# A change to a kernel

A Trainium2 kernel in raw Bass. Each change is traced through the code before it is run; then its result is given, and at the end why.

## The inputs

From the reference program:

~~~python
D_MODEL = 1024
BATCH = 1
SEQ = 512
DEPTH = 2
GRID_W = 64
CTX_LEN = 256
HEAD_DIM = 64
NA_HEADS = 4
NA_WIN_R = 8
NA_WIN_C = 16
ML_HEADS = 4
ML_CONV = 3
ML_CHUNK = 128
MLA_HEADS = 8
MLA_NOPE = 64
MLA_ROPE = 32
MLA_V = 64
Q_LORA = 384
KV_LORA = 256
NA_W = NA_HEADS * HEAD_DIM
ML_W = ML_HEADS * HEAD_DIM
MLA_W = MLA_HEADS * MLA_V
D_MIX = NA_W + ML_W + MLA_W
D_FF = -(-8 * D_MODEL // (3 * 256)) * 256
ROPE_BASE = 10000.0
EPS = 1e-6
Q_BLOCK = 128
NA_SCALE = HEAD_DIM ** -0.5
MLA_SCALE = (MLA_NOPE + MLA_ROPE) ** -0.5
IN_SPLITS = (NA_W, NA_W, NA_W, ML_W, ML_W, ML_W, ML_W, 4 * ML_HEADS, Q_LORA, KV_LORA, MLA_ROPE)
IN_OFFSETS = tuple(sum(IN_SPLITS[:i + 1]) for i in range(len(IN_SPLITS) - 1))
D_IN = sum(IN_SPLITS)
kernel_name = 'hybrid_na_mlstm_mla_dit_block'
_drawn_inputs = setup_inputs
def setup_inputs(seed: int = 0) -> dict:
    key = jax.random.key(seed)
    ks = jax.random.split(key, 24)
    D = D_MODEL
    def nrm(k, shape, s):
        return jax.random.normal(k, shape, jnp.float32) * s
    lin = jnp.linspace(3.0, 6.0, ML_HEADS, dtype=jnp.float32)
    zer = jnp.zeros((ML_HEADS,), jnp.float32)
    gate_base = jnp.concatenate([zer, lin, zer, lin])[None, :]
    return {
        'x': nrm(ks[0], (BATCH, SEQ, D), 1.0),
        'c': nrm(ks[1], (BATCH, D), 1.0),
        'ctx': nrm(ks[2], (BATCH, CTX_LEN, D), 1.0),
        'c_ctx': nrm(ks[3], (D,), 1.0),
        'w_mod': nrm(ks[4], (DEPTH, D, 6 * D), 0.5 * D ** -0.5),
        'b_mod': nrm(ks[5], (DEPTH, 6 * D), 0.02),
        'g_mix': 1.0 + nrm(ks[6], (DEPTH, D), 0.05),
        'g_ffn': 1.0 + nrm(ks[7], (DEPTH, D), 0.05),
        'w_in': nrm(ks[8], (DEPTH, D, D_IN), D ** -0.5),
        'b_gate': gate_base + nrm(ks[9], (DEPTH, 4 * ML_HEADS), 0.1),
        'na_qk_gain': 1.0 + nrm(ks[10], (DEPTH, 2, HEAD_DIM), 0.05),
        'na_rpb': nrm(ks[11], (DEPTH, NA_HEADS, 2 * NA_WIN_R - 1, 2 * NA_WIN_C - 1), 0.2),
        'ml_conv_w': nrm(ks[12], (DEPTH, ML_CONV, 2 * ML_W), ML_CONV ** -0.5),
        'ml_conv_b': nrm(ks[13], (DEPTH, 2 * ML_W), 0.02),
        'ml_head_gain': 1.0 + nrm(ks[14], (DEPTH, ML_HEADS, HEAD_DIM), 0.05),
        'mla_gq': 1.0 + nrm(ks[15], (DEPTH, Q_LORA), 0.05),
        'mla_gkv': 1.0 + nrm(ks[16], (DEPTH, KV_LORA), 0.05),
        'w_uq': nrm(ks[17], (DEPTH, Q_LORA, MLA_HEADS * (MLA_NOPE + MLA_ROPE)), Q_LORA ** -0.5),
        'w_ukv': nrm(ks[18], (DEPTH, KV_LORA, MLA_HEADS * (MLA_NOPE + MLA_V)), KV_LORA ** -0.5),
        'mla_qk_gain': 1.0 + nrm(ks[19], (DEPTH, 2, MLA_NOPE + MLA_ROPE), 0.05),
        'w_out': nrm(ks[20], (DEPTH, D_MIX, D), D_MIX ** -0.5),
        'w_ffn_in': nrm(ks[21], (DEPTH, D, 2 * D_FF), D ** -0.5),
        'w_ffn_out': nrm(ks[22], (DEPTH, D_FF, D), D_FF ** -0.5),
    }
def setup_inputs(seed=0):
    import zlib
    import numpy as np
    out = dict(_drawn_inputs(seed))
    spreads = {}
    factors = {'g_mix': 6.633,
     'na_qk_gain': 8.0,
     'na_rpb': 8.0,
     'ml_conv_b': 36.826,
     'ml_head_gain': 8.0,
     'mla_gq': 8.0,
     'mla_gkv': 8.0,
     'mla_qk_gain': 8.0}
    for name, (base, spread) in spreads.items():
        noise = np.random.default_rng([zlib.crc32(name.encode()), seed]).standard_normal(out[name].shape)
        drawn = base * np.exp(spread * noise) if base else spread * noise
        out[name] = __import__('jax').numpy.asarray(drawn.astype(out[name].dtype))
    for name, factor in factors.items():
        out[name] = (out[name] * factor).astype(out[name].dtype)
    return out
~~~

## The kernel

This version passes the check below. Parts that the changes do not touch are left out, as marked.

~~~python
import concourse.bass as bass
from concourse import mybir
from contextlib import ExitStack
import numpy as np
D_MODEL, SEQ, CTX_LEN, DEPTH = 1024, 512, 256, 2
TOK = CTX_LEN + SEQ
GRID_W, HEAD_DIM = 64, 64
NA_HEADS, NA_WIN_R, NA_WIN_C = 4, 8, 16
ML_HEADS, ML_CHUNK = 4, 128
MLA_HEADS, NOPE, ROPE, V_DIM = 8, 64, 32, 64
QK_DIM = NOPE + ROPE
Q_LORA, KV_LORA = 384, 256
# ... lines 13 to 15 left out
P = 128
KT = D_MODEL // P
TT = TOK // P
CT = CTX_LEN // P
NG = 4 * ML_HEADS
NDR = 2 * NA_WIN_R - 1
NDC = 2 * NA_WIN_C - 1
NEG = -1.0e30
# ... lines 24 to 30 stand in the diff
FF_IN, FF_OUT = [], []
_u = FF0
for _n in FF_GROUPS:
    FF_IN.append(_u)
    FF_OUT.append(_u + 2 * _n)
    _u += 2 * _n + KT
UNITS = _u
RAW = 4
MODU = 12
MODC = 2 * MODU
# ... lines 41 to 47 stand in the diff
C_CONV = 70
C_HG = 86
C_CQ, C_CKV = 88, 91
C_MQ, C_MK = 93, 94
# ... lines 52 to 56 left out
def build(nc, x_t, c_t, w_mod, w_stream, cols, rpb, c_f32, c_rope, c_gate, c_dir, out):
    fp32, fp32r, bf16 = mybir.dt.float32, mybir.dt.float32r, mybir.dt.bfloat16
    ALU, ACT, AX = mybir.AluOpType, mybir.ActivationFunctionType, mybir.AxisListType
    es = ExitStack()
    with es:
        def sb(name, shape, dt=fp32, stack=es):
            return stack.enter_context(nc.sbuf_tensor(name, shape, dt))
        def sem(name):
            return es.enter_context(nc.semaphore(name))
        xres = sb("xres", [P, KT, TOK])
        hhi = sb("hhi", [P, KT, TOK], fp32r)
        hlo = sb("hlo", [P, KT, TOK], fp32r)
# ... lines 69 to 71 left out
        consts = sb("consts", [P, 3 * P + 256 + 64 + 2])
        ident = consts[:, 0:P]
        ones = consts[:, P:2 * P]
        ones2 = consts[:, 2 * P:3 * P]
        band = consts[:, 3 * P:3 * P + 256]
# ... lines 77 to 82 stand in the diff
        amix = sb("amix", [P, DEPTH, 2, KT, 2])
        cin = sb("cin", [P, KT, 2])
        csil = sb("csil", [P, KT, 32])
        eps = sb("eps", [P, 1])
        stat = sb("stat", [P, 2, 8])
        psum = es.enter_context(nc.psum_tensor("psum", [P, 8 * 512], fp32))
        def bank(n):
            return psum[:, 512 * n:512 * n + 512]
# ... lines 91 to 126 left out
        def ma_scope(a):
            d = dict(cqhi=a("cqhi", [P, 3, TOK], fp32r), cqlo=a("cqlo", [P, 3, TOK], fp32r),
                     ckhi=a("ckhi", [P, 2, TOK], fp32r), cklo=a("cklo", [P, 2, TOK], fp32r),
                     kr=a("krraw", [P, TOK]), sqk=a("masqk", [P, TOK]), sqq=a("masqq", [P, TOK]),
# ... lines 131 to 137 stand in the diff
                     rec=a("marec", [P, TOK]), of=a("maof", [P, TOK]))
            return d
        def ff_scope(a):
            return dict(uhi=a("uhi", [P, 8, TOK], fp32r), ulo=a("ulo", [P, 8, TOK], fp32r),
                        sa=a("ffsa", [P, 2, TOK]), uf=a("ffuf", [P, 2, TOK]))
        RNG, NRM, NA, ML, MA, FF = (scope(f) for f in (ring_scope, norm_scope, na_scope, ml_scope, ma_scope, ff_scope))
        mrow = RNG["row"]
        dirm = mrow[:, 0:2 * P]
        xin = [sem(f"xin{k}") for k in range(KT)]
# ... lines 147 to 152 left out
        w_used = sem("w_used")
# ... lines 154 to 165 left out
        out_done = sem("out_done")
        sq2, rs2 = sem("head_squares"), sem("head_rsqrt")
        bias_ps, bias_ev, o_ps = sem("bias_ps"), sem("bias_ev"), sem("o_ps")
        ml_t, ml_a, ml_d = sem("ml_tensor"), sem("ml_scalar"), sem("ml_vector")
        ma_t, ma_a, ma_d = sem("ma_tensor"), sem("ma_scalar"), sem("ma_vector")
        bank_full = [sem(f"bank_full{i}") for i in range(4)]
        bank_free = [sem(f"bank_free{i}") for i in range(4)]
        k_proj, q_proj, k_sq, q_sq = sem("k_projected"), sem("q_projected"), sem("k_squares"), sem("q_squares")
        k_r, q_r, k_t, q_t = sem("k_rsqrt"), sem("q_rsqrt"), sem("k_scaled"), sem("q_scaled")
# ... lines 175 to 180 stand in the diff
            for g, n in enumerate(FF_GROUPS):
                if j < at + n:
                    return FF_IN[g] - FF0 + 2 * (j - at)
# ... lines 184 to 188 left out
        def u0(l, off):
            return l * UNITS + off
# ... lines 191 to 194 left out
        def ranges(full):
            return [(CTX_LEN, TOK), (0, CTX_LEN)] if full else [(CTX_LEN, TOK)]
# ... lines 197 to 241 left out
        def lat_x(l, h, i):
            return TT * (MLA_HEADS * l + h) + i + 1
        def lat_back(l, h, i, n):
            at = lat_steps(l) * h + i - n
            return (at // lat_steps(l), at % lat_steps(l)) if at >= 0 else None
        def ring_order():
            order = []
            for l in range(DEPTH):
                full, n = l < DEPTH - 1, lat_steps(l)
                for h in range(-2, MLA_HEADS + 1):
                    now, nxt, nxt2 = 0 <= h < MLA_HEADS, 0 <= h + 1 < MLA_HEADS, 0 <= h + 2 < MLA_HEADS
# ... lines 253 to 282 stand in the diff
        Q_PS = psum[:, 512 * 3:512 * 3 + TOK]
        AV_BANK = 7
        XQ, CQ = slice(0, SEQ), slice(SEQ, TOK)
        def o_rows(h):
            return slice(64 * (h % 2), 64 * (h % 2) + 64), slice(64 - 64 * (h % 2), 128 - 64 * (h % 2))
# ... lines 288 to 290 left out
        def v_pairs(x):
            return x[:, 2:8, :].rearrange("p k t -> p (k t)").rearrange("p (j t n) -> p j t n", j=MLA_HEADS // 2, t=TT)
# ... lines 293 to 365 left out
        def _(act):
            A = nc.scalar.activation
            chain, hi_next, nph, smalls = [0], [0], [0], [0]
            def seq(ins):
                chain[0] += 1
                ins.then_inc(act_chain, 1)
                act.wait_ge(act_chain, chain[0])
# ... lines 373 to 378 left out
            def his(upto):
                while hi_next[0] < min(upto, DEPTH * UNITS):
                    hi(hi_next[0], hi_next[0], first=hi_next[0] < 2)
                    hi_next[0] += 1
            def barrier(next_unit):
                his(next_unit + 2)
                nph[0] += 1
                act.drain().then_inc(act_phase, 1)
                act.wait_ge(pe_phase, nph[0])
                act.wait_ge(dve_phase, nph[0])
# ... lines 389 to 571 left out
            def latent_act(l, full):
                n, scale = lat_steps(l), QK_DIM ** -0.5
                G = lambda h: MLA_HEADS * l + h
                qw = TOK if full else SEQ
                rk, rq = MA["r"][:, 0, :], MA["r"][:, 1, :]
                def filled(*name):
                    at = RINGS[(l,) + name]
                    act.wait_ge(bank_full[at % 4], at // 4 + 1)
                    return bank(RING_BANKS[at % 4]), at % 4
                def probs(h, i):
# ... lines 582 to 586 left out
                    back = lat_back(l, h, i, 3)
# ... lines 588 to 593 left out
                    A(MA["phi"][:, s % 3, :], src, ACT.Exp, scale=scale).then_inc(bank_free[b], 1)
                def v_hi(t):
                    src, b = filled("v", t)
                    v = src.rearrange("p (j a n) -> p j a n", j=MLA_HEADS // 2, a=2)
                    A(v_heads(hhi, t, 0), v[:, :, 0, :], ACT.Copy)
                    A(v_heads(hhi, t, 1), v[:, :, 1, :], ACT.Copy).then_inc(ma_v, 1)
                def k_square(h):
# ... lines 601 to 607 stand in the diff
                        act.wait_ge(k_lo, G(h))
                    for x, (c0, c1) in enumerate(((CTX_LEN, TOK), (0, CTX_LEN))):
                        src, b = filled("sumk", h, x)
                        A(rk[:, c0:c1], src[:, 0:c1 - c0], ACT.Ln, bias=eps[:, 0:1], scale=1.0 / QK_DIM).then_inc(bank_free[b], 1)
                    act.wait_ge(bank_free[b], RINGS[l, "sumk", h, 1] // 4 + 1)
                    A(rk, rk, ACT.Exp, scale=-0.5).then_inc(k_r, 1)
                def q_rsqrt(h):
                    if G(h):
                        act.wait_ge(q_lo, G(h))
                    for x, cs in enumerate((XQ, CQ) if full else (XQ,)):
                        src, b = filled("sumq", h, x)
                        A(rq[:, cs], src[:, 0:cs.stop - cs.start], ACT.Ln, bias=eps[:, 0:1],
                          scale=1.0 / QK_DIM).then_inc(bank_free[b], 1)
                    act.wait_ge(bank_free[b], RINGS[l, "sumq", h, 1 if full else 0] // 4 + 1)
                    A(rq[:, 0:qw], rq[:, 0:qw], ACT.Exp, scale=-0.5).then_inc(q_r, 1)
                def k_round(h):
                    act.wait_ge(k_t, G(h) + 1)
                    A(MA["khi"][0:96, h % 2, :], rk[0:96, :], ACT.Copy).then_inc(k_hi, 1)
                def q_round(h):
                    act.wait_ge(q_t, G(h) + 1)
                    A(MA["qhi"][0:96, h % 2, 0:qw], rq[0:96, 0:qw], ACT.Copy).then_inc(q_hi, 1)
# ... lines 629 to 688 stand in the diff
                                row(h + 1, 1)
            def ff_act(l, full):
                q0 = 0 if full else CTX_LEN
# ... lines 692 to 711 left out
            for l in range(DEPTH):
# ... lines 713 to 715 left out
                barrier(u0(l, NA_QK))
                for pr in range(2):
                    na_pair(l, pr, full)
                    barrier(u0(l, NA_QK) + 2 * pr + 2)
                    att_act(NA, l, "na", (2 * pr, 2 * pr + 1), 1.0)
                    barrier(u0(l, NA_QK) + 2 * pr + 2)
                his(u0(l, ML_G))
                barrier(u0(l, ML_G))
                ml_act(l, full)
# ... lines 725 to 731 stand in the diff
                his(u0(l, FF0) + 2)
                ff_act(l, full)
                barrier(u0(l + 1, 0))
        @block.tensor
        def _(pe):
            mm = nc.tensor.matmul
            nph, nfill = [0], [0]
            def barrier():
                nph[0] += 1
                pe.drain().then_inc(pe_phase, 1)
                pe.wait_ge(act_phase, nph[0])
                pe.wait_ge(dve_phase, nph[0])
            def mm3(dst, ah, al, bh, bl, first, last):
                mm(dst, ah, bh, start=first, stop=False)
                mm(dst, ah, bl, start=False, stop=False)
                return mm(dst, al, bh, start=False, stop=last)
            def unit(u):
                pe.wait_ge(lo_done, u + 1)
                return whi[:, u % 2, :], wlo[:, u % 2, :]
            def feature_unit(u, pair, rr, srch=None, srcl=None, m=P, nk=KT, at=0, done=True, tiles=None, last=None):
                srch, srcl = (hhi, hlo) if srch is None else (srch, srcl)
                wh, wl = whi[:, u % 2, :], wlo[:, u % 2, :]
# ... lines 754 to 818 left out
            def na_inputs(l):
                ua, ub = u0(l, NA_V), u0(l, NA_V) + 1
                (ah, al), (bh, bl) = unit(ua), unit(ub)
                for k in range(KT):
                    pe.wait_ge(h_lo, 16 * l + k + 1)
                    wh, wl = (ah, al) if k < 4 else (bh, bl)
# ... lines 825 to 875 left out
                def inverse(h, s, b, blk, qt, nk):
                    pe.wait_ge(s_rs, s + 1)
                    if b >= 2:
                        pe.wait_ge(o_lo, b - 1)
                    mm(bank(6 + b % 2)[:, 256 + P * qt:256 + P * qt + P], ones, S["dg"][:, s % 2, :],
                       start=True, stop=True).then_inc(inv_ps, 1)
# ... lines 882 to 1048 left out
            def latent_pe(l, full):
                n = lat_steps(l)
                G = lambda h: MLA_HEADS * l + h
# ... lines 1052 to 1058 left out
                def scores(h, i):
# ... lines 1060 to 1070 left out
                    else:
                        at = RINGS[l, "row", h, 1]
                        pe.wait_ge(bank_free[at % 4], at // 4 + 1)
                        for k in range(CT):
                            ks = slice(P * k, P * k + P)
                            ins = mm3(dst[:, CTX_LEN * k:CTX_LEN * k + CTX_LEN], kh[:, ks], kl[:, ks],
                                      qh[:, CQ], ql[:, CQ], True, True)
                    ins.then_inc(bank_full[b], 1)
                def values(h, i):
# ... lines 1080 to 1087 stand in the diff
                        dst, b = fill("avc", h)
                        for k in range(CT):
                            cs = slice(CTX_LEN * k, CTX_LEN * k + CTX_LEN)
                            ins = mm3(dst[:, 0:CTX_LEN], v_ones(hhi, h, k), v_ones(hlo, h, k), MA["phi"][:, s % 3, cs],
                                      MA["plo"][:, s % 3, cs], k == 0, k == CT - 1)
                        ins.then_inc(bank_full[b], 1)
                def v_tile(t):
                    wh, wl = unit(u0(l, MA_V))
                    dst, b = fill("v", t)
                    for k in range(2):
                        ts, c = slice(P * t, P * t + P), slice(512 * k, 512 * k + 512)
                        mm(dst, MA["ckhi"][:, k, ts], wh[:, c], start=k == 0, stop=False)
# ... lines 1100 to 1119 stand in the diff
                        cs = XQ if r0 else CQ
                        if r0 == 0:
                            pe.wait_ge(k_sq, G(h) + 1)
                        for k in range(3):
# ... lines 1124 to 1132 stand in the diff
                        dst, b = fill("sumk", h, x)
                        mm(dst[:, 0:r1 - r0], ones[0:96, :], MA["sqk"][0:96, r0:r1], start=True, stop=True).then_inc(bank_full[b], 1)
                def q_sums(h):
                    pe.wait_ge(q_sq, G(h) + 1)
                    for x, cs in enumerate((XQ, CQ) if full else (XQ,)):
                        dst, b = fill("sumq", h, x)
                        mm(dst[:, 0:cs.stop - cs.start], ones[0:96, :], MA["sqq"][0:96, cs], start=True, stop=True)\
                            .then_inc(bank_full[b], 1)
                def max_scores(h, t):
                    dst, b = fill("max", h, t)
                    mm(dst, MA["qhi"][0:96, h % 2, P * t:P * t + P], MA["khi"][0:96, h % 2, CTX_LEN:TOK],
                       start=True, stop=True).then_inc(bank_full[b], 1)
                def max_context(h, pair):
                    if pair == 0:
                        pe.wait_ge(k_hi, G(h) + 1)
                        pe.wait_ge(q_hi, G(h) + 1)
                    dst, b = fill("ctx", h, pair)
                    for x in range(2):
                        t = 2 * pair + x
                        ins = mm(dst[:, CTX_LEN * x:CTX_LEN * x + CTX_LEN], MA["qhi"][0:96, h % 2, P * t:P * t + P],
                                 MA["khi"][0:96, h % 2, 0:CTX_LEN], start=True, stop=True)
# ... lines 1154 to 1196 stand in the diff
            def ff_in_unit(u, par, ab, full, tiles=None):
                wh, wl = unit(u)
                dst = ff_psum(par, ab, full)
# ... lines 1200 to 1268 left out
        def _(dve):
            V = nc.vector
            chain, nph, taken = [0], [0], [0]
            def seq(ins):
                chain[0] += 1
                ins.then_inc(dve_chain, 1)
                dve.wait_ge(dve_chain, chain[0])
            def barrier():
                nph[0] += 1
                dve.drain().then_inc(dve_phase, 1)
                dve.wait_ge(pe_phase, nph[0])
                dve.wait_ge(act_phase, nph[0])
# ... lines 1281 to 1602 left out
            def latent_dve(l, full):
                n = lat_steps(l)
                G = lambda h: MLA_HEADS * l + h
                qw = TOK if full else SEQ
                rk, rq, mx = MA["r"][:, 0, :], MA["r"][:, 1, :], MA["mx"]
                def filled(*name):
                    at = RINGS[(l,) + name]
                    dve.wait_ge(bank_full[at % 4], at // 4 + 1)
                    return bank(RING_BANKS[at % 4]), at % 4
                def probs_lo(h, i):
                    s = lat_step(l, h, i)
                    at = RINGS[l, "st", h, i]
                    dve.wait_ge(bank_free[at % 4], at // 4 + 1)
                    V.tensor_tensor(MA["plo"][:, s % 3, :], MA["p"][:, s % 2, :], MA["phi"][:, s % 3, :],
                                    ALU.subtract).then_inc(p_lo, 1)
                def v_lo(t):
                    at = RINGS[l, "v", t]
                    dve.wait_ge(ma_v, TT * l + t + 1)
                    v = bank(RING_BANKS[at % 4]).rearrange("p (j a n) -> p j a n", j=MLA_HEADS // 2, a=2)
# ... lines 1622 to 1627 stand in the diff
                def q_scale(h):
                    dve.wait_ge(q_r, G(h) + 1)
                    seq(V.scalar_tensor_tensor(rq[:, 0:qw], Q_PS[:, 0:qw], lc[:, l, C_MQ:C_MQ + 1], rq[:, 0:qw], ALU.mult, ALU.mult))
                    rotate(rq[:, XQ]).then_inc(q_t, 1)
                def k_rest(h):
                    dve.wait_ge(k_hi, G(h) + 1)
                    V.tensor_tensor(MA["klo"][0:96, h % 2, :], rk[0:96, :], MA["khi"][0:96, h % 2, :], ALU.subtract).then_inc(k_lo, 1)
                def q_rest(h):
# ... lines 1636 to 1714 stand in the diff
                for g, n in enumerate(FF_GROUPS):
                    b, bo = u0(l, FF_IN[g]), u0(l, FF_OUT[g])
                    gj, gx = l * HG + j0, l * XPL + (3 + g) * KT
                    for j in range(j0, j0 + n):
                        uf, hi_, lo_ = FF["uf"][:, j % 2, q0:], FF["uhi"][:, j - j0, q0:], FF["ulo"][:, j - j0, q0:]
                        dve.wait_ge(ff_sa, l * HG + j + 1)
                        V.tensor_tensor(uf, FF["sa"][:, j % 2, q0:], ff_psum(j % 2, 1, full), ALU.mult).then_inc(ff_uf, 1)
# ... lines 1722 to 1736 left out
                    mod_mix(1, 1)
            V.memset(csil[:, :, :], 0.0).then_inc(csil_zero, 1)
            V.memset(eps[:, :], EPS).then_inc(ff_free, 2)
# ... lines 1740 to 1745 stand in the diff
            for l in range(DEPTH):
                full = l < DEPTH - 1
                norm_phase(l, 0, True)
                seq(V.drain())
                na_inputs(l)
                barrier()
# ... lines 1752 to 1770 left out
def weight_units(w_in, w_uq, w_ukv, w_out, w_ffn_in, w_ffn_out):
# ... lines 1772 to 1779 left out
    for l in range(DEPTH):
        def put(u, *parts):
            flat = np.concatenate([x.reshape(P, -1) for x in parts], axis=1)
            s[l, u, :, :flat.shape[1]] = flat
# ... lines 1784 to 1795 left out
        for at, n in ((0, 0), (64, 1), (32, 2), (96, 3)):
# ... lines 1797 to 1807 left out
        put(MA_KR, r)
        uq = rows(w_uq[l]).reshape(P, Q_LORA // P, MLA_HEADS, QK_DIM)
        uq = np.concatenate([uq, uq[..., NOPE + h2:], uq[..., NOPE:NOPE + h2]], axis=-1)
# ... lines 1811 to 1817 stand in the diff
            put(ML_OUT + j, wo[:, 2:4, 4 * j:4 * j + 4].transpose(0, 2, 1, 3))
        for j in range(4):
            put(MA_OUT + j, wo[:, 4:8, 2 * j:2 * j + 2].transpose(0, 2, 1, 3))
# ... lines 1821 to 1916 left out
def kernel(**inputs):
# ... lines 1918 to 1921 left out
    aps = [nc.dram_tensor(k, v.shape, mybir.dt.from_np(v.dtype), kind="ExternalInput").ap() for k, v in arrays.items()]
    aps.append(nc.dram_tensor("out", (P, KT, SEQ), mybir.dt.float32, kind="ExternalOutput").ap())
# ... lines 1924 to 1927 left out
~~~

## The check

Each version is built for the chip and then run in the instruction-level simulator with its race detector on. The run must end, and the outputs must be finite and agree with the reference within bounds. A version can fail by a data race, a semaphore race, a deadlock, NaN or inf, wrong values, a read of memory that it has not written, or a refusal by the build. The simulator fills memory that was never written with NaN and refuses most reads of bytes that still belong to an earlier tile.

## Change 1, to the kernel above

~~~diff
--- before.py
+++ after.py
@@ -24,7 +24,8 @@
 UW = 1024
 NA_V, NA_QK, NA_OUT = 0, 2, 6
 ML_G, ML_QK, ML_O, ML_V, ML_OUT = 8, 9, 13, 15, 17
-MA_CQ, MA_KR, MA_CKV, MA_V, MA_HEAD, MA_OUT = 19, 22, 23, 25, 26, 30
+MA_CQ, MA_KR, MA_CKV, MA_V, MA_OUT = 19, 22, 23, 26, 30
+MA_HEAD = (25, 27, 28, 29)
 FF0 = 34
 FF_GROUPS = (8, 8, 6)
 assert sum(FF_GROUPS) * P == D_FF
@@ -41,7 +42,7 @@
 MOD_HEAD = 8
 MOD_GATE = 12
 RING = 3
-RING_AT = 21344
+RING_AT = 21216
 C_GMIX, C_GFFN, C_BMOD = 0, 8, 16
 C_NAQ, C_NAK = 64, 66
 C_GI, C_GF, C_GM = 67, 68, 69
@@ -77,6 +78,7 @@
         colmask = consts[:, 3 * P + 256:3 * P + 320]
         msel = consts[:, 3 * P + 320:3 * P + 322]
         identb = sb("identb", [P, P], bf16)
+        identr = sb("identr", [P, P], fp32r)
         dirmask = sb("dirmask", [P, 2, P], bf16)
         lc = sb("lc", [P, DEPTH, NCOL])
         mods = sb("mods", [P, DEPTH, 48, 2])
@@ -131,7 +133,7 @@
                      r=a("mar", [P, 2, TOK]), tab=a("marope", [P, SEQ]), rt=a("mart", [P, SEQ]),
                      qhi=a("maqhi", [P, 2, TOK], fp32r), qlo=a("maqlo", [P, 2, TOK], fp32r),
                      khi=a("makhi", [P, 2, TOK], fp32r), klo=a("maklo", [P, 2, TOK], fp32r),
-                     mx=a("mamax", [P, 16]))
+                     mx=a("mamax", [P, 8]), mn=a("maneg", [P, 8], fp32r))
             with ExitStack() as s:
                 d.update(t=sb("mat", [P, TOK], fp32, s))
             d.update(p=a("map", [P, 2, 512]), phi=a("maphi", [P, 3, 512], fp32r), plo=a("maplo", [P, 3, 512], fp32r),
@@ -175,6 +177,7 @@
         k_hi, q_hi, k_lo, q_lo = sem("k_hi"), sem("q_hi"), sem("k_lo"), sem("q_lo")
         p_lo, av_x, col_max = sem("p_lo"), sem("values_x"), sem("col_max")
         o_rec, o_mul, o_hi, ma_v = sem("o_inverse"), sem("o_scaled"), sem("o_hi"), sem("v_hi")
+        oc_rec, oc_hi = sem("o_inverse_context"), sem("o_hi_context")
         HG = D_FF // P
         def FFU(j):
             at = 0
@@ -253,30 +256,29 @@
                     for i in range(n):
                         if now:
                             order.append((l, "st", h, i))
-                        if h == -2 and i < TT:
-                            order.append((l, "v", i))
-                        if nxt and i == 0:
-                            order += [(l, "sumq", h + 1, x) for x in range(2 if full else 1)]
-                        if nxt and i in (2, 3):
-                            order.append((l, "ctx", h + 1, i - 2))
-                        if nxt and i == 3:
-                            order.append((l, "max", h + 1, 0))
-                        if nxt and i == 4:
-                            order += [(l, "max", h + 1, 1), (l, "max", h + 1, 2)]
-                        if nxt and i == 5:
-                            order.append((l, "max", h + 1, 3))
-                            if full:
-                                order.append((l, "ctx", h + 1, 2))
-                        if nxt2 and i == 4:
-                            order += [(l, "sumk", h + 2, x) for x in range(2)]
+                        if i == 4 and nxt:
+                            order += [(l, "max", h + 1, 0), (l, "max", h + 1, 1)]
+                        if i == 5 and nxt:
+                            order += [(l, "max", h + 1, 2), (l, "max", h + 1, 3)]
+                        if i == 6 and nxt:
+                            order.append((l, "ctx", h + 1, 2))
                         back = lat_back(l, h, i, 2)
                         if back is not None and back[0] < MLA_HEADS and back[1] == TT:
                             order.append((l, "avc", back[0]))
-                        if nxt and i == n - 1:
+                        if i == 3 and nxt:
+                            order += [(l, "ctx", h + 1, 0), (l, "ctx", h + 1, 1)]
+                        if i == 4 and nxt2:
+                            order += [(l, "sumk", h + 2, x) for x in range(2)]
+                        if i == n - 1 and nxt2:
+                            order += [(l, "sumq", h + 2, x) for x in range(2 if full else 1)]
+                        if h == -1 and i < TT:
+                            order.append((l, "v", i))
+                        if i == n - 1 and nxt:
                             order += [(l, "row", h + 1, x) for x in range(2 if full else 1)]
             return {name: at for at, name in enumerate(order)}
-        def o_count(l, h, x):
-            return (2 * h if l < DEPTH - 1 else MLA_HEADS * (DEPTH - 1) * 2 + h) + x
+        def c_done(l, h):
+            at = RINGS[l, "avc", h]
+            return bank_free[at % 4], at // 4 + 1
         RINGS = ring_order()
         RING_BANKS = (0, 1, 2, 6)
         K_PS = psum[:, 512 * 4 + 256:512 * 6]
@@ -601,7 +603,10 @@
                     act.wait_ge(k_proj, G(h) + 1)
                     A(MA["sqk"][0:64, :], K_PS[0:64, :], ACT.Square).then_inc(k_sq, 1)
                 def q_square(h):
-                    act.wait_ge(q_proj, G(h) + 1)
+                    if h % 2:
+                        act.wait_ge(w_used, u0(l, MA_HEAD[h // 2]) + 1)
+                    else:
+                        act.wait_ge(q_proj, G(h) // 2 + 1)
                     A(MA["sqq"][0:96, 0:qw], Q_PS[0:96, 0:qw], ACT.Square).then_inc(q_sq, 1)
                 def k_rsqrt(h):
                     if G(h):
@@ -629,60 +634,58 @@
                 def row(h, x):
                     src, b = filled("row", h, x)
                     cs = (XQ, CQ)[x]
-                    A(MA["qhi"][96:97, h % 2, cs], src[96:97, 0:cs.stop - cs.start], ACT.Copy, scale=-1.0).then_inc(bank_free[b], 1)
-                def inverse(h, x):
+                    A(MA["qhi"][96:97, h % 2, cs], src[0:1, 0:cs.stop - cs.start], ACT.Copy, scale=-1.0).then_inc(bank_free[b], 1)
+                def inverse(h):
                     ro, rs = o_rows(h)
-                    cs = (XQ, CQ)[x]
-                    if x == 0:
-                        act.wait_ge(av_x, lat_x(l, h, TT - 1))
-                        src = bank(AV_BANK)
-                    else:
-                        src, b = filled("avc", h)
-                    m = o_count(l, h, x)
-                    if m:
-                        act.wait_ge(o_mul, m)
-                    seq(A(MA["rec"][ro, cs], src[rs, 0:cs.stop - cs.start], ACT.Ln))
-                    A(MA["rec"][ro, cs], MA["rec"][ro, cs], ACT.Exp, scale=-1.0).then_inc(o_rec, 1)
-                def o_round(h, x):
+                    act.wait_ge(av_x, lat_x(l, h, TT - 1))
+                    if G(h):
+                        act.wait_ge(o_mul, G(h))
+                    seq(A(MA["rec"][ro, XQ], bank(AV_BANK)[rs, :], ACT.Ln))
+                    A(MA["rec"][ro, XQ], MA["rec"][ro, XQ], ACT.Exp, scale=-1.0).then_inc(o_rec, 1)
+                def inverse_context(h):
                     ro, rs = o_rows(h)
-                    cs, ts = (XQ, CQ)[x], (slice(CTX_LEN, TOK), slice(0, CTX_LEN))[x]
-                    act.wait_ge(o_mul, o_count(l, h, x) + 1)
-                    A(hhi[ro, h // 2, ts], MA["of"][ro, cs], ACT.Copy).then_inc(o_hi, 1)
+                    src, b = filled("avc", h)
+                    if h:
+                        act.wait_ge(*c_done(l, h - 1))
+                    seq(A(MA["rec"][ro, CQ], src[rs, 0:CTX_LEN], ACT.Ln))
+                    A(MA["rec"][ro, CQ], MA["rec"][ro, CQ], ACT.Exp, scale=-1.0).then_inc(oc_rec, 1)
+                def o_round(h):
+                    ro, rs = o_rows(h)
+                    act.wait_ge(o_mul, G(h) + 1)
+                    A(hhi[ro, h // 2, CTX_LEN:TOK], MA["of"][ro, XQ], ACT.Copy).then_inc(o_hi, 1)
+                def o_round_context(h):
+                    ro, rs = o_rows(h)
+                    act.wait_ge(*c_done(l, h))
+                    A(hhi[ro, h // 2, 0:CTX_LEN], MA["of"][ro, CQ], ACT.Copy).then_inc(oc_hi, 1)
                 for h in range(-2, MLA_HEADS + 1):
                     now, nxt, nxt2, was = (0 <= x < MLA_HEADS for x in (h, h + 1, h + 2, h - 1))
-                    if nxt2 and h % 2 == 0 and h >= 0:
-                        his(u0(l, MA_HEAD) + (h + 2) // 2 + 2)
-                    if h == MLA_HEADS - 2:
-                        his(u0(l, MA_OUT) + 2)
                     for i in range(n):
                         if now:
                             probs(h, i)
-                        if h == -2 and i < TT:
-                            v_hi(i)
-                            if i == TT - 1:
-                                his(u0(l, MA_HEAD) + 2)
                         if i == 0 and nxt:
                             q_rsqrt(h + 1)
                             k_round(h + 1)
-                        if i == 2:
-                            if nxt:
-                                q_round(h + 1)
-                            if was:
-                                inverse(h - 1, 0)
-                                if full:
-                                    inverse(h - 1, 1)
-                        if i == 3:
-                            if nxt2:
-                                k_square(h + 2)
-                            if was:
-                                o_round(h - 1, 0)
-                        if i == 4:
-                            if nxt2:
-                                q_square(h + 2)
-                            if was and full:
-                                o_round(h - 1, 1)
+                        if i == 0 and h in (1, 3, 6):
+                            his(u0(l, {1: MA_HEAD[2], 3: MA_HEAD[3], 6: MA_OUT + 1}[h]) + 1)
+                        if i == (1 if full else 2) and was:
+                            inverse(h - 1)
+                        if i == 2 and nxt:
+                            q_round(h + 1)
+                        if i == 2 and was and full:
+                            inverse_context(h - 1)
+                        if i == 3 and nxt2:
+                            k_square(h + 2)
+                        if i == 3 and was:
+                            o_round(h - 1)
+                        if i == 4 and was and full:
+                            o_round_context(h - 1)
                         if i == 5 and nxt2:
+                            q_square(h + 2)
                             k_rsqrt(h + 2)
+                        if h == -1 and i < TT:
+                            v_hi(i)
+                        if h == -1 and i == n - 1:
+                            his(u0(l, MA_HEAD[1]) + 1)
                         if i == n - 1 and nxt:
                             row(h + 1, 0)
                             if full:
@@ -725,7 +728,7 @@
                 his(u0(l, MA_CQ))
                 barrier(u0(l, MA_CQ))
                 ma_act(l, full)
-                barrier(u0(l, MA_V))
+                barrier(u0(l, MA_HEAD[0]))
                 latent_act(l, full)
                 barrier(u0(l, MA_OUT))
                 norm_phase(l, 1, full)
@@ -1080,8 +1083,8 @@
                     s = lat_step(l, h, i)
                     pe.wait_ge(p_lo, s + 1)
                     if i < TT:
-                        if i == 0 and o_count(l, h, 0):
-                            pe.wait_ge(o_mul, o_count(l, h, 0) - (1 if full and h else 0))
+                        if i == 0 and G(h):
+                            pe.wait_ge(o_mul, G(h))
                         mm3(bank(AV_BANK), v_ones(hhi, h, i), v_ones(hlo, h, i), MA["phi"][:, s % 3, :],
                             MA["plo"][:, s % 3, :], i == 0, i == TT - 1).then_inc(av_x, 1)
                     else:
@@ -1100,20 +1103,18 @@
                         mm(dst, MA["cklo"][:, k, ts], wh[:, c], start=False, stop=False)
                         ins = mm(dst, MA["ckhi"][:, k, ts], wl[:, c], start=False, stop=k == 1)
                     ins.then_inc(bank_full[b], 1)
-                def k_project(h):
-                    wh, wl = unit(u0(l, MA_HEAD) + h // 2)
+                def k_project(h, r0, r1):
+                    wh, wl = unit(u0(l, MA_HEAD[h // 2]))
                     if G(h):
-                        pe.wait_ge(k_t, G(h))
-                    for r0, r1 in ranges(True):
-                        if r0 == 0 and G(h):
-                            pe.wait_ge(q_t, G(h))
-                        for k in range(2):
-                            c = 512 * (h % 2) + 384 + 64 * k
-                            ins = mm3(K_PS[0:64, r0:r1], wh[:, c:c + 64], wl[:, c:c + 64],
-                                      MA["ckhi"][:, k, r0:r1], MA["cklo"][:, k, r0:r1], k == 0, k == 1)
-                    ins.then_inc(k_proj, 1)
+                        pe.wait_ge(q_t if r0 == 0 else k_t, G(h))
+                    for k in range(2):
+                        c = 512 * (h % 2) + 384 + 64 * k
+                        ins = mm3(K_PS[0:64, r0:r1], wh[:, c:c + 64], wl[:, c:c + 64],
+                                  MA["ckhi"][:, k, r0:r1], MA["cklo"][:, k, r0:r1], k == 0, k == 1)
+                    if r0 == 0:
+                        ins.then_inc(k_proj, 1)
                 def q_project(h):
-                    wh, wl = unit(u0(l, MA_HEAD) + h // 2)
+                    wh, wl = unit(u0(l, MA_HEAD[h // 2]))
                     if G(h):
                         pe.wait_ge(q_t, G(h))
                     for r0, r1 in ranges(full):
@@ -1124,9 +1125,7 @@
                             c = 512 * (h % 2) + P * k
                             ins = mm3(Q_PS[:, cs], wh[:, c:c + P], wl[:, c:c + P],
                                       MA["cqhi"][:, k, r0:r1], MA["cqlo"][:, k, r0:r1], k == 0, k == 2)
-                    ins.then_inc(q_proj, 1)
-                    if h % 2:
-                        pe.drain().then_inc(w_used, 1)
+                    ins.then_inc(w_used if h % 2 else q_proj, 1)
                 def k_sums(h):
                     pe.wait_ge(k_sq, G(h) + 1)
                     for x, (r0, r1) in enumerate(ranges(True)):
@@ -1154,43 +1153,49 @@
                     ins.then_inc(bank_full[b], 1)
                 def max_row(h, x):
                     dst, b = fill("row", h, x)
-                    pe.wait_ge(col_max, (2 * G(h) if full else MLA_HEADS * (DEPTH - 1) + G(h)) + x + 1)
+                    if x == 0:
+                        pe.wait_ge(col_max, G(h) + 1)
+                    else:
+                        at = RINGS[l, "ctx", h, 2]
+                        pe.wait_ge(bank_free[at % 4], at // 4 + 1)
                     for t in range(2 if x else 4):
-                        c = 12 + t if x else 8 + t
-                        ins = mm(dst[96:97, P * t:P * t + P], MA["mx"][:, c:c + 1], ident, start=True, stop=True)
+                        c = 4 + t if x else t
+                        ins = mm(dst[0:1, P * t:P * t + P], MA["mn"][:, c:c + 1], identr[:, :], start=True, stop=True)
                     ins.then_inc(bank_full[b], 1)
                 for h in range(-2, MLA_HEADS + 1):
                     now, nxt, nxt2 = (0 <= x < MLA_HEADS for x in (h, h + 1, h + 2))
                     for i in range(n):
                         if now:
                             scores(h, i)
-                        if h == -2 and i < TT:
+                        if i == 2 and nxt2:
+                            k_project(h + 2, CTX_LEN, TOK)
+                        if i == 3 and nxt2:
+                            k_project(h + 2, 0, CTX_LEN)
+                        if i == 4 and nxt:
+                            max_scores(h + 1, 0)
+                            max_scores(h + 1, 1)
+                        if i == 4 and nxt2:
+                            q_project(h + 2)
+                        if i == 5 and nxt:
+                            max_scores(h + 1, 2)
+                            max_scores(h + 1, 3)
+                        if i == 6 and nxt:
+                            max_context(h + 1, 2)
+                        back = lat_back(l, h, i, 2)
+                        if back is not None and back[0] < MLA_HEADS:
+                            values(*back)
+                        if i == 3 and nxt:
+                            max_context(h + 1, 0)
+                            max_context(h + 1, 1)
+                        if i == 4 and nxt2:
+                            k_sums(h + 2)
+                        if i == n - 1 and nxt2:
+                            q_sums(h + 2)
+                        if h == -1 and i < TT:
                             v_tile(i)
                             if i == TT - 1:
                                 pe.drain().then_inc(w_used, 1)
-                        if nxt and i == 0:
-                            q_sums(h + 1)
-                        if nxt2 and i == 2:
-                            k_project(h + 2)
-                        if nxt and i in (2, 3):
-                            max_context(h + 1, i - 2)
-                        if nxt and i == 3:
-                            max_scores(h + 1, 0)
-                        if nxt2 and i == 3:
-                            q_project(h + 2)
-                        if nxt and i == 4:
-                            max_scores(h + 1, 1)
-                            max_scores(h + 1, 2)
-                        if nxt and i == 5:
-                            max_scores(h + 1, 3)
-                            if full:
-                                max_context(h + 1, 2)
-                        if nxt2 and i == 4:
-                            k_sums(h + 2)
-                        back = lat_back(l, h, i, 2)
-                        if back is not None and back[0] < MLA_HEADS:
-                            values(*back)
-                        if nxt and i == n - 1:
+                        if i == n - 1 and nxt:
                             max_row(h + 1, 0)
                             if full:
                                 max_row(h + 1, 1)
@@ -1622,6 +1627,7 @@
                     V.tensor_tensor(v_heads(hlo, t, 0), v[:, :, 0, :], v_heads(hhi, t, 0), ALU.subtract)
                     V.tensor_tensor(v_heads(hlo, t, 1), v[:, :, 1, :], v_heads(hhi, t, 1), ALU.subtract).then_inc(bank_free[at % 4], 1)
                 def k_scale(h):
+                    dve.wait_ge(q_sq, G(h) + 1)
                     dve.wait_ge(k_r, G(h) + 1)
                     V.scalar_tensor_tensor(rk[0:64, :], K_PS[0:64, :], lc[0:64, l, C_MK:C_MK + 1], rk[0:64, :], ALU.mult, ALU.mult)
                     V.tensor_tensor(rk[64:96, :], MA["kr"][64:96, :], rk[64:96, :], ALU.mult).then_inc(k_t, 1)
@@ -1636,79 +1642,80 @@
                     dve.wait_ge(q_hi, G(h) + 1)
                     V.tensor_tensor(MA["qlo"][0:96, h % 2, 0:qw], rq[0:96, 0:qw], MA["qhi"][0:96, h % 2, 0:qw],
                                     ALU.subtract).then_inc(q_lo, 1)
+                def v_ones_set():
+                    one = ones[:, 0:64].unsqueeze(1).broadcast_to([P, TT, 64])
+                    for j in range(MLA_HEADS // 2):
+                        V.tensor_scalar(v_pairs(hhi)[:, j, :, 64:128], one, 1.0, None, ALU.mult)
+                        V.tensor_scalar(v_pairs(hlo)[:, j, :, 64:128], one, 0.0, None, ALU.mult)
                 def max_x(h, t):
                     src, b = filled("max", h, t)
                     V.tensor_reduce(mx[:, t:t + 1], src, AX.X, ALU.max).then_inc(bank_free[b], 1)
                 def max_c(h, pair):
                     src, b = filled("ctx", h, pair)
-                    c = (4, 6, 12)[pair]
-                    ins = V.tensor_reduce(mx[:, c:c + 2], src.rearrange("p (t k) -> p t k", t=2), AX.X, ALU.max)
-                    ins.then_inc(bank_free[b], 1)
+                    dst = MA["mn"][:, 4:6] if pair == 2 else mx[:, 4 + 2 * pair:6 + 2 * pair]
+                    V.tensor_reduce(dst, src.rearrange("p (t k) -> p t k", t=2), AX.X, ALU.max).then_inc(bank_free[b], 1)
                 def max_both(h):
                     at = RINGS[l, "max", h, 3]
                     dve.wait_ge(bank_free[at % 4], at // 4 + 1)
-                    V.tensor_tensor(mx[:, 8:12], mx[:, 0:4], mx[:, 4:8], ALU.max).then_inc(col_max, 1)
-                def o_scale(h, x):
+                    V.tensor_tensor(MA["mn"][:, 0:4], mx[:, 0:4], mx[:, 4:8], ALU.max).then_inc(col_max, 1)
+                def o_scale(h):
                     ro, rs = o_rows(h)
-                    cs = (XQ, CQ)[x]
-                    m = o_count(l, h, x)
-                    dve.wait_ge(o_rec, m + 1)
-                    if x == 0:
-                        if m:
-                            dve.wait_ge(o_hi, m)
-                        V.tensor_tensor(MA["of"][ro, cs], bank(AV_BANK)[ro, :], MA["rec"][ro, cs], ALU.mult).then_inc(o_mul, 1)
-                    else:
-                        at = RINGS[l, "avc", h]
-                        seq(V.tensor_tensor(MA["of"][ro, cs], bank(RING_BANKS[at % 4])[ro, 0:CTX_LEN], MA["rec"][ro, cs], ALU.mult))
-                        V.drain().then_inc(bank_free[at % 4], 1)
-                        V.drain().then_inc(o_mul, 1)
-                def o_rest(h, x):
+                    dve.wait_ge(o_rec, G(h) + 1)
+                    if G(h):
+                        dve.wait_ge(o_hi, G(h))
+                    V.tensor_tensor(MA["of"][ro, XQ], bank(AV_BANK)[ro, :], MA["rec"][ro, XQ], ALU.mult).then_inc(o_mul, 1)
+                def o_scale_context(h):
                     ro, rs = o_rows(h)
-                    cs, ts = (XQ, CQ)[x], (slice(CTX_LEN, TOK), slice(0, CTX_LEN))[x]
-                    dve.wait_ge(o_hi, o_count(l, h, x) + 1)
-                    V.tensor_tensor(hlo[ro, h // 2, ts], MA["of"][ro, cs], hhi[ro, h // 2, ts], ALU.subtract)
-                one = ones[:, 0:64].unsqueeze(1).broadcast_to([P, TT, 64])
-                for j in range(MLA_HEADS // 2):
-                    V.tensor_scalar(v_pairs(hhi)[:, j, :, 64:128], one, 1.0, None, ALU.mult)
-                    V.tensor_scalar(v_pairs(hlo)[:, j, :, 64:128], one, 0.0, None, ALU.mult)
+                    at = RINGS[l, "avc", h]
+                    dve.wait_ge(oc_rec, h + 1)
+                    if h:
+                        dve.wait_ge(oc_hi, h)
+                    V.tensor_tensor(MA["of"][ro, CQ], bank(RING_BANKS[at % 4])[ro, 0:CTX_LEN], MA["rec"][ro, CQ],
+                                    ALU.mult).then_inc(bank_free[at % 4], 1)
+                def o_rest(h):
+                    ro, rs = o_rows(h)
+                    dve.wait_ge(o_hi, G(h) + 1)
+                    V.tensor_tensor(hlo[ro, h // 2, CTX_LEN:TOK], MA["of"][ro, XQ], hhi[ro, h // 2, CTX_LEN:TOK], ALU.subtract)
+                def o_rest_context(h):
+                    ro, rs = o_rows(h)
+                    dve.wait_ge(oc_hi, h + 1)
+                    V.tensor_tensor(hlo[ro, h // 2, 0:CTX_LEN], MA["of"][ro, CQ], hhi[ro, h // 2, 0:CTX_LEN], ALU.subtract)
                 for h in range(-2, MLA_HEADS + 1):
                     now, nxt, was = (0 <= x < MLA_HEADS for x in (h, h + 1, h - 1))
                     for i in range(n):
-                        if h == -2 and i < TT:
-                            v_lo(i)
                         if i == 0 and nxt:
                             k_scale(h + 1)
                         if i == 1 and nxt:
                             q_scale(h + 1)
-                        if i == 2:
-                            if was:
-                                o_scale(h - 1, 0)
-                                if full:
-                                    o_scale(h - 1, 1)
-                            if nxt:
-                                k_rest(h + 1)
-                                q_rest(h + 1)
-                        if i == 3:
-                            if nxt:
-                                max_c(h + 1, 0)
-                                max_c(h + 1, 1)
-                            if was:
-                                o_rest(h - 1, 0)
-                        if i == 4:
-                            if nxt:
-                                max_x(h + 1, 0)
-                                max_x(h + 1, 1)
-                            if was and full:
-                                o_rest(h - 1, 1)
+                        if i == 2 and was:
+                            o_scale(h - 1)
+                        if i == 2 and nxt:
+                            k_rest(h + 1)
+                            q_rest(h + 1)
+                        if i == 3 and was and full:
+                            o_scale_context(h - 1)
+                        if i == 3 and nxt:
+                            max_c(h + 1, 0)
+                            max_c(h + 1, 1)
+                        if i == 4 and nxt:
+                            max_x(h + 1, 0)
+                            max_x(h + 1, 1)
                         if i == 5 and nxt:
                             max_x(h + 1, 2)
                             max_x(h + 1, 3)
                             max_both(h + 1)
-                            if full:
-                                max_c(h + 1, 2)
-                                V.drain().then_inc(col_max, 1)
+                        if i == 6 and nxt:
+                            max_c(h + 1, 2)
+                        if i == 4 and was:
+                            o_rest(h - 1)
+                        if i == 5 and was and full:
+                            o_rest_context(h - 1)
                         if now:
                             probs_lo(h, i)
+                        if h == -1 and i < TT:
+                            if i == 0:
+                                v_ones_set()
+                            v_lo(i)
             def ff_dve(l, full):
                 q0 = 0 if full else CTX_LEN
                 j0 = 0
@@ -1740,6 +1747,7 @@
             V.memset(stat[:, :, :], 0.0).then_inc(x_free, 2)
             dve.wait_ge(const_in, 48)
             V.tensor_copy(identb[:, :], ident)
+            V.tensor_copy(identr[:, :], ident)
             V.tensor_copy(dirmask[:, :, :], dirm.rearrange("p (d s) -> p d s", d=2))
             seq(V.tensor_scalar(lc[:, :, C_NAQ:C_NAQ + 2], lc[:, :, C_NAQ:C_NAQ + 2],
                                 HEAD_DIM ** -0.5, None, ALU.mult))
@@ -1811,7 +1819,7 @@
         ukv = rows(w_ukv[l]).reshape(P, KV_LORA // P, MLA_HEADS, NOPE + V_DIM)
         put(MA_V, ukv[..., NOPE:])
         for j in range(MLA_HEADS // 2):
-            put(MA_HEAD + j, uq[:, :, 2 * j], ukv[:, :, 2 * j, :NOPE], uq[:, :, 2 * j + 1], ukv[:, :, 2 * j + 1, :NOPE])
+            put(MA_HEAD[j], uq[:, :, 2 * j], ukv[:, :, 2 * j, :NOPE], uq[:, :, 2 * j + 1], ukv[:, :, 2 * j + 1, :NOPE])
         wo = rows(w_out[l]).reshape(P, KT, KT, P)
         for j in range(2):
             put(NA_OUT + j, wo[:, 0:2, 4 * j:4 * j + 4].transpose(0, 2, 1, 3))
~~~

### Trace

1. Hunks in order.
 - Unit map: MA_V becomes 26 and MA_HEAD becomes (25, 27, 28, 29). RING_AT falls by 128.
 - New `identr` [P,P] fp32r. `mx` shrinks to 8 columns, and `mn` [P,8] fp32r is new.
 - New semaphores `oc_rec` and `oc_hi`. `ring_order` is rewritten, and `o_count` is replaced by `c_done`.
 - Scalar: `q_square` waits `w_used` for odd heads and `q_proj` for even ones. `row` reads partition 0. The inverse and rounding steps are split per context, and the loop is reordered with new `his` calls.
 - Tensor: `k_project` is split by range, `q_project` signals `w_used` or `q_proj`, `max_row` uses `mn` and `identr`, and the loop is reordered.
 - Vector: `k_scale` also waits `q_sq`, reductions go into `mn`, o_scale and o_rest are split, and the loop is reordered.
 - Setup writes `identr`, and the host packs units by `MA_HEAD[j]`.

2. Weight units. Does `w_used` still rise in unit order? At h=-1, i=4 `q_project(1)` signals unit 25. At i=5 the V unit, 26, is signalled by `pe.drain().then_inc(w_used, 1)`. Heads 3, 5 and 7 then signal 27, 28 and 29 at h=1, 3 and 5. `barrier(u0(l, MA_HEAD[0]))` rounds through unit 26. `his(MA_HEAD[1] + 1)` at h=-1 rounds unit 27, whose slot was held by 25. The calls at h=1, 3 and 6 round 28, 29 and then 30-31, each after its slot's former unit was signalled. Order holds.

3. `q_proj` counts even heads only. For h=0, l=1 the wait is 8//2+1 = 5, the fifth even head. The count agrees.

4. K and Q share bank 4: Q_PS covers columns 1536-2303 and K_PS covers 2304-3071. Can Scalar's `q_square` read bank 4 while Vector's `k_scale` reads it? For one head the wait on `k_r` already orders the two, since `k_rsqrt(h)` follows `q_square(h)` on Scalar; the added `dve.wait_ge(q_sq, G(h) + 1)` repeats that order. `q_project` on the context columns waits `k_sq`, and the context part of `k_project` waits `q_t`, with `k_t` already waited on by the latent part.

5. `mn` and `identr`. `mn[:, 0:4]` is written by `max_both` and signalled by `col_max`. `mn[:, 4:6]` is written by `max_c(h, 2)`, whose `bank_free` is waited on by `max_row(h, 1)`. For head h+1, rewriting follows a wait on a max or ctx fill that PE issued after the previous `max_row`, and MATMULs complete in program order. Both matmul operands are fp32r, and `identr` is written by Vector in setup.

6. Do PE's fills follow `ring_order`? At each i the ring has st; max 0,1 (i=4); max 2,3 (i=5); ctx 2 (i=6); avc; ctx 0,1 (i=3); sumk; sumq; v; row. PE's loop has scores, the maxima, `max_context(…, 2)`, `values`, `max_context` 0 and 1, `k_sums`, `q_sums`, `v_tile`, `max_row`. The sequences match, so each fill has its intended bank. The body of `fill` is left out. A slot has four banks, `RING_BANKS = (0, 1, 2, 6)`, chosen by `at % 4`.

7. Can a bank be needed before its consumer runs? Layer 0, head-steady iteration, n=7. Let avc be entry a (i=1).
 - i=2: st is a+1. i=3: st a+2, ctx0 a+3, ctx1 a+4. ctx1 needs avc's bank, freed by `o_scale_context` at Vector i=3, ahead of `max_c`. It needs Scalar's `inverse_context` at i=2, which does not depend on ctx1. Clear.
 - i=4: st a+5, max0 a+6, max1 a+7, sumk a+8 and a+9. sumk1 needs st4's bank, freed by `probs(h, 4)`.
 - i=5: st a+10, max2 a+11, max3 a+12. max3 needs sumk0's bank, freed by `k_rsqrt` at Scalar i=5, whose inputs are already issued.
 - i=6: st a+13, ctx2 a+14, sumq0 a+15, sumq1 a+16, row0 a+17, row1 a+18. row0 needs st6's bank (freed by `probs`), and row1 needs ctx2's (freed at Vector i=6).
 - Next iteration, i=0: st is a+19, in the bank of a+15, which is sumq0. Who frees sumq0? Only `q_rsqrt`, by `.then_inc(bank_free[b], 1)`.

8. The first time this occurs is layer 0, entering h=0. At h=-1, i=6, `nxt` (head 0) and `nxt2` (head 1) hold. The entries are ctx2 of head 0, `("sumq", 1, 0)` = p, `("sumq", 1, 1)` = p+1, `("row", 0, 0)` = p+2 and `("row", 0, 1)` = p+3. No v entry falls at i=6, since v needs i < 6. At h=0, i=0, `("st", 0, 0)` = p+4, the same bank as p.
 Scalar at h=0, i=0 runs `if now: probs(h, i)` first, then `q_rsqrt(h + 1)`. `probs(0, 0)` needs its st bank, filled by PE's `scores(0, 0)`. PE may fill p+4 only after p is released. The release of p stands in `q_rsqrt(1)`, behind `probs(0, 0)` in Scalar's own stream.

9. Is there another way out? Did Scalar issue `q_rsqrt(1)` earlier? At h=-1 it issues `q_rsqrt(0)`, at i=0; head 1 comes only at h=0. Does anyone else release sumq? The only reader printed is `q_rsqrt`, and Vector's `q_scale(1)` waits on `q_r` from it. Scalar therefore waits on `bank_full` for p+4, PE waits on `bank_free` for p, and Vector stops behind them at `k_scale`/`probs_lo`. If the unseen `fill` had no such wait, scores would overwrite the sum before it was read. A ring with `bank_free` counts waits there.

10. Was the order safe before? Previously sumq of h+1 was placed after st at i=0, so `probs(h, 0)` never waited on it. At h=-2 in the new code no row entries follow sumq, and at h=-1 `q_rsqrt(0)` precedes `v_hi`, so v0, v1 and v2 proceed. In layer 1 sumq and row have one entry each, leaving st two entries later. The cycle belongs to layer 0.

11. Remaining places. With full set, `inverse` at i=1 needs the last latent `values` step, which PE runs at i=0. `of` and `rec` context halves are guarded by `oc_hi` and `c_done`; both context counts run only in layer 0. `row` goes from partition 0 to 96, both quadrant starts. No fault there.

12. Ranking: the ring cycle between `scores(0, 0)`, `probs(0, 0)` and `q_rsqrt(1)` occurs on every schedule, in the first latent-attention phase. No earlier fault was found. The forecast is that the run stops there in a deadlock.

Verdict before the run: it deadlocks (chance of passing: 4 in 100).

### Result

The version deadlocked.

~~~text
DeadlockException: Deadlock detected!
simulate(): machine quiescent with 19 timeline(s) still parked — deadlock:
  core 0 I-1362: parked on SemWait { wait: SyncWait { sync_type: semaphore, id: 175, ant_name: Some("bank_full3"), wait_mode: sem_ge_imm, wait_value: Some(6), wait_reg: None }, receive_overhead_ns: 8 }
  core 0 I-16919: parked on SemWait { wait: SyncWait { sync_type: semaphore, id: 179, ant_name: Some("bank_free3"), wait_mode: sem_ge_imm, wait_value: Some(6), wait_reg: None }, receive_overhead_ns: 7 }
[cut]
~~~

## Trying a fix

Steps 8 and 9 found it. With p = 19, `("st", 0, 0)` is entry 23: `probs(0, 0)` waits for `bank_full3` at 6 and `probs_lo(0, 0)` for `bank_free3` at 6. The tensor engine's wait is cut. Scalar must release sumq before `probs`.

~~~diff
--- before.py
+++ after.py
@@ -661,8 +661,9 @@
                     now, nxt, nxt2, was = (0 <= x < MLA_HEADS for x in (h, h + 1, h + 2, h - 1))
                     for i in range(n):
+                        if i == 0 and nxt:
+                            q_rsqrt(h + 1)
                         if now:
                             probs(h, i)
                         if i == 0 and nxt:
-                            q_rsqrt(h + 1)
                             k_round(h + 1)
                         if i == 0 and h in (1, 3, 6):
~~~

`q_rsqrt(1)` needs only `q_lo` from `q_rest(0)`, which Vector issues at h=-1, i=2, and sums that PE issued before the row entries, so entry 19 is released and `scores(0, 0)` can fill 23. `k_round` stays behind `probs`, which orders its write after the previous head's scores. Recounting both layers' rings shows no further cycle, with 21 entries per steady head in layer 0. The risk is a fault in the rest of the large change that the early stop hid. Chance of passing: 84 in 100.

The patched version passed the check.

The run confirms that the deadlock is gone, and the check found no second fault behind it; the patched version was not run on a chip. The patch cures the fault. It gives up `probs(h, 0)` being queued ahead of `q_rsqrt(h + 1)`, in layer 1 too, where no cycle stood. Putting sumq back behind st in the ring and in PE's loop should also break the cycle (not run), but undoes part of the change.

## Why change 1 failed

One stream must not wait for something that depends on a release standing later in that same stream; this comes from the code. Before the change, sumq of head h+1 followed `("st", h, 0)` in the ring, so `probs(h, 0)` never depended on that release. The Trainium skill's page "Debugging Trainium Hangs" names unsatisfiable semaphore waits as a cause of hangs, so a chip would likely hang too (not run).

The trace in hindsight. The forecast was right, and by the real cause; steps 8 and 9 decided it. Two details are off. Step 9's "Vector stops behind them at `k_scale`/`probs_lo`" is false for `k_scale`: `k_r` and `q_sq` of head 1 are signalled by Scalar at h=-1, i=5, so Vector gets past it and stops at `probs_lo`. Step 10's "leaving st two entries later" holds for later heads of layer 1; entering head 0 there, v5 lies between, so it is three (if n = 6; `lat_steps` is left out). Neither alters the finding. Step 9 rested on the left-out `fill`; the deadlock fits a ring that blocks rather than overwrites, and the patched version, which only moves the release ahead of `probs`, passed.

To carry over. When a shared bank ring is reordered, number its entries, across loop boundaries too. For each fill, check that the release of the entry that last held its bank, here four places earlier, does not depend on the new fill, either by standing behind its consumer in one engine's stream or through waits on other engines.
